# A change to a kernel

A Trainium2 kernel in raw Bass. Each change is traced through the code before it is run; then its result is given, and at the end why.

## The inputs

From the reference program:

~~~python
D_MODEL = 2048
BATCH = 1
SEQ = 512
DEPTH = 1
CTX_LEN = 256
GRID_W = 64
W_CONV = 1024
CONV_K = 3
SSM_H = 16
SSM_P = 64
W_SSM = 1024
SSM_G = W_SSM // SSM_H
W_FFT = 1024
FFT_GROUPS = 4
FFT_GW = W_FFT // FFT_GROUPS
N_BRANCH = 3
RMS_EPS = 1e-6
U_OFF = 4 * W_CONV
IN_WIDTH = 4 * W_CONV + 2 * W_SSM + 2 * W_FFT + N_BRANCH * D_MODEL
kernel_name = "hybrid_conv_s5_fnet_parallel_dit_block"
_drawn_inputs = setup_inputs
def setup_inputs(seed: int = 0) -> dict:
    key = jax.random.key(seed)
    ks = jax.random.split(key, 26)
    f32 = jnp.float32
    nrm = lambda k, shape, std: jax.random.normal(k, shape, f32) * std
    inp = {}
    inp['x'] = nrm(ks[0], (BATCH, SEQ, D_MODEL), 1.0)
    inp['c'] = nrm(ks[1], (BATCH, D_MODEL), 1.0)
    inp['ctx'] = nrm(ks[2], (BATCH, CTX_LEN, D_MODEL), 1.0)
    inp['c_ctx'] = nrm(ks[3], (D_MODEL,), 1.0)
    inp['w_ada'] = nrm(ks[4], (DEPTH, D_MODEL, 3 * D_MODEL), 0.5 * D_MODEL ** -0.5)
    inp['b_ada'] = nrm(ks[5], (DEPTH, 3 * D_MODEL), 0.01)
    inp['g_pre'] = 1.0 + nrm(ks[6], (DEPTH, D_MODEL), 0.02)
    inp['g_post'] = 1.0 + nrm(ks[7], (DEPTH, D_MODEL), 0.02)
    inp['w_in'] = nrm(ks[8], (DEPTH, D_MODEL, IN_WIDTH), D_MODEL ** -0.5)
    inp['conv_w'] = nrm(ks[9], (DEPTH, CONV_K, W_CONV), CONV_K ** -0.5)
    inp['ssm_lam_re'] = -0.5 + nrm(ks[10], (DEPTH, 2, SSM_G, SSM_P), 0.01)
    inp['ssm_lam_im'] = (math.pi * jnp.arange(SSM_P, dtype=f32)
                         + nrm(ks[11], (DEPTH, 2, SSM_G, SSM_P), 0.01))
    inp['ssm_log_dt'] = jax.random.uniform(ks[12], (DEPTH, 2, SSM_G), f32,
                                           minval=math.log(1e-3), maxval=math.log(1e-1))
    inp['ssm_b_re'] = nrm(ks[13], (DEPTH, 2, SSM_G, SSM_P, SSM_H), (2 * SSM_H) ** -0.5)
    inp['ssm_b_im'] = nrm(ks[14], (DEPTH, 2, SSM_G, SSM_P, SSM_H), (2 * SSM_H) ** -0.5)
    inp['ssm_c_re'] = nrm(ks[15], (DEPTH, 2, SSM_G, SSM_H, SSM_P), SSM_P ** -0.5)
    inp['ssm_c_im'] = nrm(ks[16], (DEPTH, 2, SSM_G, SSM_H, SSM_P), SSM_P ** -0.5)
    inp['ssm_d'] = nrm(ks[17], (DEPTH, W_SSM), 1.0)
    inp['glu_wa'] = nrm(ks[18], (DEPTH, W_SSM, W_SSM), W_SSM ** -0.5)
    inp['glu_wb'] = nrm(ks[19], (DEPTH, W_SSM, W_SSM), W_SSM ** -0.5)
    inp['fourier_w'] = nrm(ks[20], (DEPTH, W_FFT, W_FFT), W_FFT ** -0.5)
    inp['proj_a'] = nrm(ks[21], (DEPTH, W_CONV, D_MODEL), W_CONV ** -0.5)
    inp['proj_b'] = nrm(ks[22], (DEPTH, W_SSM, D_MODEL), W_SSM ** -0.5)
    inp['proj_c'] = nrm(ks[23], (DEPTH, W_FFT, D_MODEL), W_FFT ** -0.5)
    inp['w_out'] = nrm(ks[24], (DEPTH, D_MODEL, D_MODEL), D_MODEL ** -0.5)
    return inp
def setup_inputs(seed=0):
    import zlib
    import numpy as np
    out = dict(_drawn_inputs(seed))
    spreads = {}
    factors = {'ctx': 64.0,
     'c_ctx': 64.0,
     'b_ada': 4.727,
     'g_pre': 5.057,
     'g_post': 67.201,
     'ssm_lam_re': 64.0,
     'ssm_lam_im': 37.824,
     'ssm_log_dt': 44.936,
     'ssm_b_re': 55.168,
     'ssm_b_im': 54.864,
     'ssm_c_re': 54.632,
     'ssm_c_im': 52.896,
     'ssm_d': 4.103,
     'glu_wa': 3.598,
     'glu_wb': 5.848,
     'proj_b': 3.57,
     'fourier_w': 2.997,
     'proj_c': 2.998}
    for name, (base, spread) in spreads.items():
        noise = np.random.default_rng([zlib.crc32(name.encode()), seed]).standard_normal(out[name].shape)
        drawn = base * np.exp(spread * noise) if base else spread * noise
        out[name] = __import__('jax').numpy.asarray(drawn.astype(out[name].dtype))
    for name, factor in factors.items():
        out[name] = (out[name] * factor).astype(out[name].dtype)
    return out
~~~

## The kernel

This version passes the check below. Parts that the changes do not touch are left out, as marked.

~~~python
import math
import numpy as np
import concourse.bass as bass
from concourse import mybir
F32 = mybir.dt.float32
F32R = mybir.dt.float32r
I32 = mybir.dt.int32
ALU = mybir.AluOpType
ACT = mybir.ActivationFunctionType
D = 2048
T = 512
TC = 256
GRID = 64
W = 1024
H, P, G = 16, 64, 64
FG, FGW = 4, 256
EPS = 1e-6
KD, KW = D // 128, W // 128
TT, CT = T // 128, TC // 128
L = 8
NC, NX = TC // L, T // L
NQ = NC + NX
TU = TC + T
GB = 128 // H
NB = G // GB
PB = GB // 2
COL = dict(xa=0, ba=W, ca=2 * W, za=3 * W, u=4 * W, zb=5 * W, f=6 * W, zc=7 * W, gl=8 * W)
NSLOT = 4
TAB = 2 * (L + 1) * 2 * GB + 2 * 2 * GB * H
GC = 256
UNIT = 8
V_BADA, V_GPRE, V_CONV, V_C, V_CC, V_END = 0, 32, 48, 72, 88, 104
class Count:
    def __init__(self, eng, sem):
        self.eng, self.sem, self.n, self.added = eng, sem, 0, 0
    def add(self, ins):
        ins.then_inc(self.sem, 1)
        self.n = self.n + 1
        self.added += 1
        return self.n
    def wait(self, n=None):
        self.eng.wait_ge(self.sem, self.n if n is None else n)
    def link(self, ins):
        self.add(ins)
        self.wait()
def repeat(eng, n, body, counts=(), peel=0):
    starts = [c.n for c, _ in counts]
    for i in range(peel):
        body(i)
    if peel < n:
        with eng.Fori(peel, n) as i:
            for (c, per), s in zip(counts, starts):
                c.n = i * per + s
            body(i)
    for (c, per), s in zip(counts, starts):
        c.n = s + n * per
def sl(i, size):
    return bass.ds(i * size, size)
def program(nc, x, c, ctx, c_ctx, w_ada, b_ada, g_pre, g_post, w_in, conv_w, lam_re, lam_im, log_dt,
# ... lines 60 to 66 left out
    def at(name, shape, off, dt=F32):
        n = int(np.prod(shape[1:])) * 4
        assert off + n <= top, (name, off, n, top)
        return nc.alloc_sbuf_tensor_at(name, shape, dt, offset=off)
    class Region:
        def __init__(self, start):
            self.p = start
        def __call__(self, name, shape, dt=F32):
            t = at(name, shape, self.p, dt)
            self.p += int(np.prod(shape[1:])) * 4
            self.p = (self.p + 31) // 32 * 32
            return t
# ... lines 79 to 81 left out
    cs = keep("cs", [128, KD, 2])
# ... lines 83 to 87 left out
    wslot = keep("wslot", [128, NSLOT, UNIT * 128])
    hx_at = keep.p
    wlo = at("wlo", [128, NSLOT, UNIT * 128], wslot_at, F32R)
# ... lines 91 to 93 left out
    whi = keep("whi", [128, 2, UNIT * 128], F32R)
# ... lines 95 to 109 left out
    V = r("V", [128, 2, GB, L * H])
    t1 = r("t1", [128, GB * (L + 1) * H * 2])
    Cp = r("Cp", [128, 2, GB, (L + 1) * H])
    VT = r("VT", [128, 2, GB, 128])
    Z = at("Z", [128, 2, 2, PB, NQ], r.p - 2 * GB * 128 * 4)
    M = r("M", [128, GB, 128])
    Tl = r("Tl", [16, GB, 15 * H])
    U = r("U", [128, GB, NQ])
    S = r("S", [128, 2, 2, PB, NQ])
    PH = r("PH", [128, 2, 2, PB, NQ])
    X = r("X", [128, 2, PB, 2, NX])
# ... lines 121 to 153 left out
    ZN = r("ZN", [128, 7, 2, P])
# ... lines 155 to 172 left out
    gsig = r("gsig", [128, T])
    gtm1 = r("gtm1", [128, T])
    gtm2 = r("gtm2", [128, T])
# ... lines 176 to 179 left out
    ones = r("ones", [128, 128])
    pp = at("pp", [128, 2, TT, FGW], r.p)
    gwt = r("gwt", [128, 4, GC])
    gacc = r("gacc", [128, GC])
# ... lines 184 to 186 left out
    GG = r("GG", [128, D])
# ... lines 188 to 190 left out
    gate_dram = nc.dram_tensor("gate_dram", (128, D), F32, kind="Internal").ap()
    tab_dram = nc.dram_tensor("tab_dram", (128, NB * TAB), F32, kind="Internal").ap()
    fw_dram = nc.dram_tensor("fw_dram", (W, W), F32, kind="Internal").ap()
    u_dram = nc.dram_tensor("u_dram", (128, NB * TU), F32, kind="Internal").ap()
    y_dram = nc.dram_tensor("y_dram", (128, NB * T), F32, kind="Internal").ap()
    ss = nc.alloc_psum_tensor("ss", [128, 4, 512], F32)
    ac = nc.alloc_psum_tensor("ac", [128, 4, 512], F32)
    sem = nc.alloc_semaphore
    ada_in, u_out, gw_in = ([sem(f"{name}{i}") for i in range(n)]
                            for name, n in (("ada_in", 4), ("u_out", 2), ("gw_in", 4)))
    w_in_s = [sem(f"w_in{i}") for i in range(NSLOT)]
    ac_free = [sem(f"ac_free{i}") for i in range(4)]
# ... lines 203 to 211 left out
    m_in, x_done, y_ps, y_pre, ph_done, sig_done, bc2, fw_out, hc_done = map(
        sem, "m_in x_done y_ps y_pre ph_done sig_done bc2 fw_out hc_done".split())
    zeroed, y128_ps, mix_done, tab_out, tab_in, u_in, us_done, y_out, y_in = map(
        sem, "zeroed y128_ps mix_done tab_out tab_in u_in us_done y_out y_in".split())
    ht_done, hh_done, w_hi, w_lo, hit_done, hl_done, hs_done, b2_done, ba_done = map(
        sem, "ht_done hh_done w_hi w_lo hit_done hl_done hs_done b2_done ba_done".split())
    ml_done, o_free, gate_used, gate_out, a_done, m_done, ge_in, ge_th, gl_sig = map(
        sem, "ml_done o_free gate_used gate_out a_done m_done ge_in ge_th gl_sig".split())
    gl_done, pw_done, p_cp, p_ps, dft_in, zc_sig, gb_ps, gg_done, gp_in = map(
        sem, "gl_done pw_done p_cp p_ps dft_in zc_sig gb_ps gg_done gp_in".split())
# ... lines 222 to 226 left out
    def ph_merge(branch, mat):
        return (KD // 4, lambda i: [q for j in range(4) for q in
                                    win(COL["gl"] + branch * D, (i, 4, j)) + [(mat, 0, 0, (i, 4, j))]])
# ... lines 230 to 234 left out
    stream = [ph_u, ph_conv, ph_merge(0, proj_a), ph_glu, ph_merge(1, proj_b), ph_f, ph_fw, ph_merge(2, proj_c)]
    U0, A0 = [0], [0]
    ACCS = (4, 4, 8, 12, 8, 4, 8, 8)
# ... lines 238 to 240 left out
    MIX = FG
    def freed(eng, k, i, a):
        eng.wait_ge(ac_free[a % 4], i * (ACCS[k] // 4) + ((A0[k] + a) // 4 + 1
                                                         + (MIX if k >= 6 and a % 4 < 2 else 0)))
    def unit(k, i, j):
        per = len(stream[k][1](0)) if k < 8 else 8
        return i * per + (U0[k] + j), (U0[k] + j) % NSLOT, \
            i * (per * 16 // NSLOT) + ((U0[k] + j) // NSLOT + 1) * 16
# ... lines 249 to 251 left out
    def _(sp):
# ... lines 253 to 258 left out
        def ada_unit(n):
            q, k = n // 4, n % 4
            col = D + q * 512 if q < 4 else (q - 4) * 512
            if n >= 4:
                sp.wait_ge(ada_used, n - 3)
            sp.dma_start(ring[:, n % 4], w_ada[k * 512:(k + 1) * 512, col:col + 512]
                         .rearrange("(k p) c -> p k c", p=128)).then_inc(ada_in[n % 4], 16)
# ... lines 266 to 283 left out
        assert not others
        def gate_loads(br, i, j):
            if j == 0 and (br or not isinstance(i, int)):
                col = i * GC + (br * 4 - 1) * GC
                if not isinstance(col, int):
                    sp.compute_val(col * 4)
                sp.wait_ge(gate_used, i * KD + br * 4 * KD)
                sp.dma_start(gate_dram[:, bass.ds(i * GC + (br * 4 - 1) * GC, GC)], gacc[:, :]).then_inc(gate_out, 16)
            if j == 0 and br == 0 and isinstance(i, int):
                sp.wait_ge(a_done, NB)
                y_store(NB - 1)
                sp.wait_ge(y_out, 16 * L * NB)
                sp.wait_ge(y_ps, NB)
                sp.dma_start(yin[:, :], y_dram[:, :]).then_inc(y_in, 16)
            for r in range(4 * j, 4 * j + 4):
                if not isinstance(i, int):
                    sp.compute_val((i * GC + (2 * D + br * 4 * GC)) * 4)
                if br or not isinstance(i, int) or r > 3:
                    sp.wait_ge(gate_used, i * KD + (br * 4 * KD + r - 3))
                sp.dma_start(gwt[:, r % 4, :],
                             w_ada[r * 128:(r + 1) * 128, bass.ds(i * GC + (2 * D + br * 4 * GC), GC)])\
                    .then_inc(gw_in[r % 4], 16)
        def u_store(i, j):
            if not isinstance(i, int):
                sp.compute_val((i * 2 + j) * (TU * 4))
            sp.wait_ge(ac_free[2 * j], i + 1)
            sp.dma_start(u_dram[:, bass.ds((i * 2 + j) * TU, TU)], uS[:, j, :]).then_inc(u_out[j], 16)
        def tab_load(b):
            if not isinstance(b, int):
                sp.compute_val(b * (TAB * 4))
                sp.wait_ge(cp_done, b)
            sp.dma_start(tab[:, :], tab_dram[:, bass.ds(b * TAB, TAB)]).then_inc(tab_in, 16)
        def u_load(b):
            for l in range(L):
                if not isinstance(b, int):
                    sp.compute_val((b * TU + l * NQ) * 4)
                    sp.wait_ge(y_ps, b)
                    sp.wait_ge(us_done, b)
                sp.dma_start(U[H * l:H * l + H, :, :],
                             u_dram.rearrange("(g h) n -> h g n", h=H)[:, :, bass.ds(b * TU + l * NQ, NQ)])\
                    .then_inc(u_in, 16)
        def y_store(b):
            for l in range(L):
                if not isinstance(b, int):
                    sp.compute_val((b * T + l * NX) * 4)
                sp.wait_ge(y_pre, b + 1)
                sp.dma_start(y_dram.rearrange("(g h) n -> h g n", h=H)[:, :, bass.ds(b * T + l * NX, NX)],
                             ys[H * l:H * l + H, :, :]).then_inc(y_out, 16)
# ... lines 332 to 343 left out
        for k, (turns, units) in enumerate(stream):
            per = len(units(0))
            def body(i):
                if k == 1 and not (isinstance(i, int) and i == 0):
                    tab_load(i)
                for j, (mat, row, col, (ii, m, jj)) in enumerate(units(i)):
                    u = i * per + (U0[k] + j)
                    s = (U0[k] + j) % NSLOT
                    cc = (ii * m + jj) * 128 + col
                    if not isinstance(cc, int):
                        sp.compute_val(cc * 4)
                    if not isinstance(u, int) or u >= NSLOT:
                        sp.wait_ge(w_used, u - (NSLOT - 1))
                    cc = (ii * m + jj) * 128 + col
                    sp.dma_start(wslot[:, s, :].rearrange("p (k c) -> p k c", k=UNIT),
                                 mat[row:row + 1024, bass.ds(cc, 128)]
                                 .rearrange("(k p) c -> p k c", p=128)).then_inc(w_in_s[s], 16)
                    if k == 0 and j % 2 and not (isinstance(i, int) and i == 0):
                        u_store(i - 1, j // 2)
                    if k == 1 and j == 1 and isinstance(i, int) and i == 0:
                        u_store(KW // 2 - 1, 0)
                        u_store(KW // 2 - 1, 1)
                        sp.wait_ge(tab_out, 16 * TAB_STORES)
                        for q in range(2):
                            sp.wait_ge(u_out[q], 8 * NB)
                        sp.wait_ge(w_used, U0[1])
                        tab_load(0)
                        u_load(0)
                    if k == 1 and j == 3 and not (isinstance(i, int) and i == 0):
                        u_load(i)
                        y_store(i - 1)
                    if k == 5 and j == 2 and isinstance(i, int):
                        sp.wait_ge(gate_used, D // GC * KD)
                        sp.dma_start(gate_dram[:, D - GC:D], gacc[:, :]).then_inc(gate_out, 16)
                    if k in (2, 4) and j % 3 == 2:
                        gate_loads(k // 2 - 1, i, j // 3)
# ... lines 380 to 386 left out
            if k == 5:
                sp.wait_ge(fw_out, 32 * FG)
                sp.wait_ge(w_used, U0[5])
                sp.dma_start(dftw[:, :, :], dft_w.rearrange("(k p) c -> p k c", p=128)).then_inc(dft_in, 16)
                sp.dma_start(dftt[:, :, :, :], dft_t.rearrange("a (k p) c -> p a k c", p=128)).then_inc(dft_in, 16)
        for cb in range(4):
            for j in range(8):
# ... lines 394 to 398 left out
                if cb == 0 and j == 3:
                    sp.wait_ge(w_used, U0[-1])
                    sp.wait_ge(gate_out, 16 * (D // GC))
                    sp.dma_start(grow[0:1, :], g_post[0:1, :]).then_inc(gp_in, 16)
                    sp.dma_start(baro[0:1, :], b_ada[0:1, 2 * D:3 * D]).then_inc(gp_in, 16)
# ... lines 404 to 413 left out
    def _(pool):
        st = Count(pool, pool_s)
        g = nc.gpsimd
        st.link(g.memset(ident[:, :], 0.0))
        g.affine_select(out=ident[:, :], in_=ident[:, :], compare_op=ALU.not_equal, fill=1.0, base=0,
                        pattern=[[-1, 128]], channel_multiplier=1).then_inc(id_done, 1)
        pool.wait_ge(pw_tab, 6)
        for k in range(KD):
            pool.wait_ge(hh_done, k + 1)
            g.tensor_tensor(hxl[:, k, :], htmp[:, k % 3, 0:T], hxh[:, k, :].bitcast(F32), ALU.subtract)\
                .then_inc(h_done, 1)
        def lo(k, i, j):
            u, s, _ = unit(k, i, j)
            pool.wait_ge(w_hi, u + 1)
            g.tensor_tensor(wlo[:, s, :], wslot[:, s, :], whi[:, (U0[k] + j) % 2, :].bitcast(F32), ALU.subtract)\
                .then_inc(w_lo, 1)
        def conv_turn(b):
            if not (isinstance(b, int) and b == 0):
                pool.wait_ge(x_done, b)
            re, im = (PH[:, ri].rearrange("p d l q -> p (d l) q") for ri in range(2))
            n, lev = 1, 0
# ... lines 435 to 449 left out
                    lo(1, b, 2)
                if lev == 6:
                    lo(1, b, 3)
            last.then_inc(ph_done, 1)
            for j in range(4, 10):
                lo(1, b, j)
        for j in range(2):
            lo(0, 0, j)
        for i in range(KW // 2):
            for j in range(2, 6):
                lo(0, i, j)
        pool.wait_ge(w_used, U0[1])
        g.memset(PH[:, 0, :, :, 0:1].rearrange("p d l q -> p (d l) q"), 1.0)
        st.link(g.memset(PH[:, 1, :, :, 0:1].rearrange("p d l q -> p (d l) q"), 0.0))
        repeat(pool, NB, conv_turn, [(st, 13)], peel=1)
        def gate_tile(br, i, r):
            n = i * KD + (br * 4 * KD + r)
            pool.wait_ge(gw_in[r % 4], i * 64 + (br * 256 + r // 4 * 16 + 16))
            scale = cs[:, r, 0:1].to_broadcast([128, GC])
            if r == 0:
                if br or not isinstance(i, int):
                    pool.wait_ge(gate_out, i * 16 + br * 64)
                g.tensor_tensor(gacc[:, :], gwt[:, 0, :], scale, ALU.mult).then_inc(gate_used, 1)
            else:
                st.link(g.tensor_tensor(gwt[:, r % 4, :], gwt[:, r % 4, :], scale, ALU.mult))
                pool.wait_ge(gate_used, n)
                g.tensor_tensor(gacc[:, :], gacc[:, :], gwt[:, r % 4, :], ALU.add).then_inc(gate_used, 1)
        def merge_turn(k):
            def body(i):
                for j in range(4):
                    lo(k, i, 3 * j + 2)
                    lo(k, i, 3 * j + 3)
                    for r in (0, 1):
                        gate_tile(k // 2 - 1, i, 4 * j + r)
                    lo(k, i, 3 * j + 4)
                    for r in (2, 3):
                        gate_tile(k // 2 - 1, i, 4 * j + r)
            return body
        pool.wait_ge(y_ps, NB)
        pool.wait_ge(a_done, NB)
        g.memset(ones[:, :], 1.0)
        for k in range(2, 9):
            turns = stream[k][0] if k < 8 else 4
            per = len(stream[k][1](0)) if k < 8 else 8
            if k in (2, 4):
                repeat(pool, turns, merge_turn(k), [(st, KD - 1)], peel=(1 if k == 2 else 0))
            elif k < 8:
                repeat(pool, turns, lambda i: [lo(k, i, j) for j in range(2, per + 2)])
            else:
                repeat(pool, turns - 1, lambda i: [lo(k, i, j) for j in range(2, per + 2)])
                for j in range(2, per):
                    lo(k, turns - 1, j)
    @blk.tensor
    def _(pe):
        mm, tr = nc.tensor.matmul, nc.tensor.transpose
        pe.wait_ge(id_done, 1)
        pe.wait_ge(vec_in, 96)
        tr(ss[:, 0, 0:V_END], vrow[:, :], ident[0:V_END, 0:V_END])
        tr(ss[:, 1, 0:G], drow[:, :, :].rearrange("n l h -> n (l h)"), ident[0:G, 0:G]).then_inc(vec_ps, 1)
        pe.wait_ge(cs_done, 1)
        def ada_half(h):
            for q in range(4 * h, 4 * h + 4):
                if q >= 4:
                    pe.wait_ge(row_cp, q - 3)
                for k in range(4):
                    n = 4 * q + k
                    pe.wait_ge(ada_in[n % 4], 16 * (n // 4 + 1))
                    for j in range(4):
                        last = mm(ac[0:2, q % 4, :], cs[:, 4 * k + j, :], ring[:, n % 4, j, :],
                                  start=(k == 0 and j == 0), stop=(k == 3 and j == 3))
                    last.then_inc(ada_used, 1)
        def cols_half(h):
            pe.wait_ge(row_cp, 4 * h + 4)
            for k in range(KD):
                n = h * KD + k
                last = tr(ss[:, 0, 2 * n:2 * n + 2], rows[:, n * 128:(n + 1) * 128], ident[0:2, 0:2])
            last.then_inc(col_ps, 1)
# ... lines 527 to 561 left out
        def product(k, i, j, nu, a, rhs):
            bank = a % 4
            mix = MIX if k >= 6 and bank < 2 else 0
            if A0[k] + a >= 4 or not isinstance(i, int) or i:
                pe.wait_ge(ac_free[bank], i * (ACCS[k] // 4) + ((A0[k] + a) // 4 + mix))
            for v in range(nu):
                u, s, arrived = unit(k, i, j + v)
                h = (U0[k] + j + v) % 2
                pe.wait_ge(w_hi, u + 1)
                for q in range(UNIT):
                    w = whi[:, h, q * 128:(q + 1) * 128]
                    xh, xl = rhs(v * UNIT + q)
                    mm(ac[:, bank, :], w, xh, start=(v == 0 and q == 0), stop=False)
                    mm(ac[:, bank, :], w, xl, start=False, stop=False)
                pe.wait_ge(w_lo, u + 1)
                for q in range(UNIT):
                    last = mm(ac[:, bank, :], wlo[:, s, q * 128:(q + 1) * 128], rhs(v * UNIT + q)[0],
                              start=False, stop=(v == nu - 1 and q == UNIT - 1))
                last.then_inc(w_used, 1)
        def u_turn(i):
            for j in range(2):
                for a in (2 * j, 2 * j + 1):
                    n = i * 4 + a
                    if a >= 4 or not isinstance(n, int) or n >= 4:
                        pe.wait_ge(ac_free[a], i)
                for v in range(2):
                    u, s, _ = unit(0, i, 2 * j + v)
                    pe.wait_ge(w_hi, u + 1)
                    for q in range(UNIT):
                        n = v * UNIT + q
# ... lines 592 to 599 left out
                        mm(ac[:, 2 * j + 1, 0:TC], w, hcl[:, n, :], start=False, stop=False)
                    pe.wait_ge(w_lo, u + 1)
                    for q in range(UNIT):
                        n = v * UNIT + q
# ... lines 604 to 609 left out
        def conv_turn(b):
# ... lines 611 to 640 left out
            for g in range(GB):
# ... lines 642 to 644 left out
                last = mm(o, Cp[:, 1, g, 0:L * H], X[:, 1, g // 2, g % 2, :], start=False, stop=True)
            last.then_inc(y_ps, 1)
        repeat(pe, NB, conv_turn, peel=1)
        def merge(k, ready):
            def body(i):
                for j in range(4):
                    product(k, i, 3 * j, 2, 2 * j, xs_of)
                    if j == 0:
                        pe.wait_ge(*ready)
                    product(k, i, 3 * j + 2, 1, 2 * j + 1, ba_of)
            repeat(pe, KD // 4, body)
        merge(2, (hs_done, KW))
        def glu_turn(i):
            for j in range(4):
                product(3, i, 4 * j, 2, 3 * j, xs_of)
                if j == 0:
                    pe.wait_ge(b2_done, KW)
                for w in range(2):
                    product(3, i, 4 * j + 2 + w, 1, 3 * j + 1 + w, b2_of)
        repeat(pe, KW // 4, glu_turn)
        merge(4, (ba_done, KW))
        def f_turn(i):
            for j in range(4):
                product(5, i, 2 * j, 2, j, xs_of)
# ... lines 669 to 672 left out
        def channels(gr):
            if gr >= 2:
                pe.wait_ge(p_cp, gr - 1)
            pair = ss[:, gr % 2 * 2:gr % 2 * 2 + 2, :].rearrange("p b (t c) -> p (b t) c", c=FGW)
            for t in range(TT):
                for q in range(2):
                    kk = 2 * gr + q
                    last = mm(pair[:, t, :], fT[:, kk * T + t * 128:kk * T + (t + 1) * 128], dftw[:, q, :],
                              start=(q == 0), stop=(q == 1))
            last.then_inc(p_ps, 1)
        channels(0)
        for gr in range(FG):
# ... lines 685 to 691 left out
            for a in range(2):
                pe.wait_ge(ac_free[a], A0[6] // 4 + gr)
                for t in range(TT):
                    last = mm(ac[:, a, :], pp[:, gr % 2, t, a * 128:(a + 1) * 128], dftt[:, a, t, :],
                              start=(t == 0), stop=(t == TT - 1))
                last.then_inc(pw_done, 1)
        def fw_turn(i):
            for j in range(4):
                product(6, i, 3 * j, 2, 2 * j, xs_of)
                if j == 0:
                    pe.wait_ge(mix_done, 1)
                product(6, i, 3 * j + 2, 1, 2 * j + 1, b2_of)
        repeat(pe, KW // 4, fw_turn)
        merge(7, (ba_done, 2 * KW))
        for cb in range(4):
# ... lines 707 to 709 left out
            for j in range(8):
                u, s, _ = unit(8, cb, j)
                pe.wait_ge(w_hi, u + 1)
                pe.wait_ge(w_lo, u + 1)
                if cb == 0:
                    pe.wait_ge(ml_done, 2 * j + 2)
                for t in range(TT):
                    if j == 0 and cb == 0:
                        pe.wait_ge(ac_free[t], A0[8] // 4 + (MIX if t < 2 else 0))
                    if j == 0 and cb > 1:
                        pe.wait_ge(o_free, 4 * (cb - 2) + t + 1)
                    for q in range(2):
                        kk = 2 * j + q
# ... lines 723 to 742 left out
    def _(act):
        st = Count(act, act_s)
# ... lines 745 to 748 left out
        def rows_half(h):
            for q in range(4 * h, 4 * h + 4):
                act.wait_ge(ada_used, 4 * q + 4)
                cp(rows[:, q * 512:(q + 1) * 512], ac[0:2, q % 4, :]).then_inc(row_cp, 1)
# ... lines 753 to 779 left out
        def hi(k, i, j):
            u, s, arrived = unit(k, i, j)
            if k or j > 1 or not isinstance(i, int) or i:
                act.wait_ge(w_used, u - 1)
            act.wait_ge(w_in_s[s], arrived)
            cp(whi[:, (U0[k] + j) % 2, :], wslot[:, s, :]).then_inc(w_hi, 1)
        for k in range(KD):
            act.wait_ge(ht_done, k + 1)
# ... lines 788 to 792 left out
        def u_turn(i):
            for j in range(2):
                hi(0, i, 2 * j + 2)
                hi(0, i, 2 * j + 3)
                act.wait_ge(w_used, i * 4 + (2 * j + 2))
                if not (isinstance(i, int) and i == 0):
                    act.wait_ge(u_out[j], i * 16)
                places = lambda q: q.rearrange("p (c l) -> p l c", l=L)
                o = uS[:, j, :].rearrange("p (l c) -> p l c", c=NQ)
                cp(o[:, :, 0:NC], places(ac[:, 2 * j + 1, 0:TC])).then_inc(ac_free[2 * j + 1], 1)
                act.wait_ge(ac_free[2 * j + 1], i + 1)
                cp(o[:, :, NC:NQ], places(ac[:, 2 * j, :])).then_inc(ac_free[2 * j], 1)
# ... lines 805 to 866 left out
        repeat(act, NB, conv_turn, peel=1)
# ... lines 868 to 874 left out
        def merge(k):
            def body(i):
                for j in range(4):
                    hi(k, i, 3 * j + 2)
                    hi(k, i, 3 * j + 3)
                    act.wait_ge(w_used, i * 12 + (U0[k] + 3 * j + 2))
                    if j:
                        freed(act, k, i, 2 * j - 1)
                    elif not isinstance(i, int) or i:
                        freed(act, k, i - 1, 7)
                    a(gsig[:, :], ac[:, (2 * j) % 4, :], ACT.Sigmoid).then_inc(ac_free[(2 * j) % 4], 1)
                    hi(k, i, 3 * j + 4)
                    if k == 2 and j % 2:
                        act.wait_ge(ge_in, i * 2 + (j + 1) // 2)
                        a(gtm1[:, :], gtm1[:, :], ACT.Tanh, scale=math.sqrt(2.0 / math.pi)).then_inc(ge_th, 1)
            repeat(act, KD // 4, body, peel=1)
        merge(2)
        def glu_turn(i):
            for j in range(4):
                hi(3, i, 4 * j + 2)
                hi(3, i, 4 * j + 3)
                act.wait_ge(w_used, i * 16 + (U0[3] + 4 * j + 2))
                if j or not isinstance(i, int) or i:
                    act.wait_ge(gl_done, i * 4 + j)
                a(gsig[:, :], ac[:, (3 * j) % 4, :], ACT.Sigmoid).then_inc(gl_sig, 1)
                hi(3, i, 4 * j + 4)
                hi(3, i, 4 * j + 5)
                act.wait_ge(w_used, i * 16 + (U0[3] + 4 * j + 4))
                a(gtm1[:, :], ac[:, (3 * j + 2) % 4, :], ACT.Sigmoid).then_inc(ac_free[(3 * j + 2) % 4], 1)
# ... lines 904 to 908 left out
        def f_turn(i):
            for j in range(4):
                hi(5, i, 2 * j + 2)
                hi(5, i, 2 * j + 3)
                act.wait_ge(w_used, i * 8 + (U0[5] + 2 * j + 2))
                cp(fT[:, bass.ds(i * (4 * T) + j * T, T)], ac[:, j, :]).then_inc(ac_free[j], 1)
# ... lines 915 to 931 left out
        def fw_turn(i):
            for j in range(4):
                hi(6, i, 3 * j + 2)
                hi(6, i, 3 * j + 3)
                act.wait_ge(w_used, i * 12 + (U0[6] + 3 * j + 2))
                if j:
                    freed(act, 6, i, 2 * j - 2)
                elif not isinstance(i, int) or i:
                    freed(act, 6, i - 1, 6)
                a(gsig[:, :], ac[:, (2 * j) % 4, :], ACT.Sigmoid).then_inc(zc_sig, 1)
                hi(6, i, 3 * j + 4)
# ... lines 943 to 946 left out
        for cb in range(4):
# ... lines 948 to 964 left out
    def _(dve):
        st = Count(dve, dve_s)
        v = nc.vector
        tt, ts_, stt, cpy = v.tensor_tensor, v.tensor_scalar, v.scalar_tensor_tensor, v.tensor_copy
        link = st.link
# ... lines 970 to 977 left out
        MAGIC = 1.5 * 2.0 ** 23
        def nearest(o, i, scale):
            link(ts_(o, i, scale, MAGIC, ALU.mult, ALU.add))
            link(ts_(o, o, MAGIC, None, ALU.subtract))
# ... lines 982 to 1038 left out
        def square(re, im, s, t):
            link(tt(s, re, re, ALU.mult))
            link(tt(t, im, im, ALU.mult))
            link(tt(im, re, im, ALU.mult))
            link(tt(re, s, t, ALU.subtract))
            link(ts_(im, im, 2.0, None, ALU.mult))
        for _ in range(3):
# ... lines 1046 to 1080 left out
        for n in range(6):
# ... lines 1082 to 1085 left out
            tt(PWr[:, n + 1, :], PWr[:, n + 1, :], a0, ALU.subtract)
            ts_(PWi[:, n + 1, :], a1, 2.0, None, ALU.mult).then_inc(pw_tab, 1)
            dve.wait_ge(pw_tab, n + 1)
        dve.wait_ge(brw_done, 1)
# ... lines 1090 to 1093 left out
        dve.wait_ge(act_s, 6)
        ts_(small[:, 40:46], small[:, 32:38], 1.0 / D, EPS, ALU.mult, ALU.add).then_inc(var_done, 1)
        dve.wait_ge(var_done, 1)
        def rsqrt(n, rt):
            dve.wait_ge(rt_done, rt)
            s40, s46, s52 = small[:, 40:40 + n], small[:, 46:46 + n], small[:, 52:52 + n]
            link(v.reciprocal(s52, s46))
            link(tt(s46, s52, s52, ALU.mult))
            link(tt(s46, s46, s40, ALU.mult))
            link(ts_(s46, s46, -0.5, 1.5, ALU.mult, ALU.add))
            return tt(s52, s52, s46, ALU.mult)
# ... lines 1105 to 1114 left out
        def context_lo(k):
            dve.wait_ge(hh_done, k + 1)
            tt(hcl[:, k, :], htmp[:, k % 3, T:TU], hch[:, k, :].bitcast(F32), ALU.subtract).then_inc(hc_done, 1)
        for k in range(KD):
            dve.wait_ge(h_ps, k + 1)
# ... lines 1120 to 1130 left out
        def powers(dst, A, e0, n, rev, b, d, T1, T2, tmp):
            shape = [128, GB, n, H]
            cols = slice(d * 8, d * 8 + 8)
            es = slice(e0, e0 + n)
            br, bi = (A_[:, es, cols].rearrange("p e g -> p g e").unsqueeze(3).to_broadcast(shape) for A_ in A)
            o = dst.rearrange("p g (m h) -> p g m h", h=H)
            if rev:
                o, tmp = o[:, :, ::-1, :], tmp[:, :, ::-1, :]
            w1, w2 = (q.unsqueeze(2).to_broadcast(shape) for q in (T1, T2))
            tt(o, br, w1, ALU.mult)
            return tt(tmp, bi, w2, ALU.mult), o
        def conv_turn(b):
            dyn = not isinstance(b, int)
            dve.wait_ge(bc2, b + 1)
            if dyn or b:
                dve.wait_ge(k_ps, b)
                dve.wait_ge(y_ps, b)
            for d in range(2):
                tmp = t1[:, d * 1152:d * 1152 + 1024].rearrange("p (g m h) -> p g m h", g=GB, m=L)
# ... lines 1150 to 1167 left out
            dve.wait_ge(cp_done, b + 1)
            dve.wait_ge(w_used, b * 8 + (U0[1] + 4))
            freed(dve, 1, b, 0)
            tt(cv[:, :], ac[:, 1, :], xas[:, :], ALU.mult).then_inc(ac_free[1], 1)
            freed(dve, 1, b, 1)
            dve.wait_ge(u_in, b * (16 * L) + 16 * L)
# ... lines 1174 to 1205 left out
            P_, S_ = (lambda ri: g3(PH[:, ri])[:, :, w]), (lambda ri: g3(S[:, ri])[:, :, w])
# ... lines 1207 to 1226 left out
            last.then_inc(t_add, 1)
            dve.wait_ge(w_used, b * 8 + (U0[1] + 8))
            dve.wait_ge(sig_done, b + 1)
            tt(cy[:, :], cy[:, :], ac[:, 2, :], ALU.mult).then_inc(ac_free[2], 1)
            tt(sg[:, :], sg[:, :], ac[:, 3, :], ALU.mult).then_inc(ac_free[3], 1)
            freed(dve, 1, b, 2)
            freed(dve, 1, b, 3)
            tt(Abr[:, sl(b, T)], cy[:, :], sg[:, :], ALU.mult).then_inc(a_done, 1)
            dve.wait_ge(y_ps, b + 1)
            dve.wait_ge(us_done, b + 1)
            yo = ys[:, :, :].rearrange("p g c -> p (g c)")
            tt(yo, yo, ss[:, 0, :], ALU.add).then_inc(y_pre, 1)
        st.add(cpy(vcv[:, :].rearrange("p (b k) -> p k b", k=3),
                   vecs[:, V_CONV:V_CONV + 24].rearrange("p (k b) -> p k b", k=3)))
        st.wait()
        dve.wait_ge(w_used, U0[1])
        dve.wait_ge(tab_out, 16 * TAB_STORES)
        for j in range(2):
            dve.wait_ge(u_out[j], 8 * NB)
        repeat(dve, NB, conv_turn, [(st, CONV_STEPS)], peel=1)
        dve.wait_ge(a_done, NB)
        dve.wait_ge(y_pre, NB)
        dve.wait_ge(y_ps, NB)
        dve.wait_ge(m_in, 128 * NB)
        dve.wait_ge(y_out, 16 * L * NB)
        for n in range(KW):
            src = Abr[:, sl(n, T)]
            dve.wait_ge(hit_done, n + 1)
            tt(bal[:, n, :], src, hit[:, n % 4, :].bitcast(F32), ALU.subtract).then_inc(hl_done, 1)
            cpy(bah[:, n, :], src).then_inc(hs_done, 1)
        dve.wait_ge(y_in, 16)
        def split(hi, lo, src=gt[:, :]):
            link(cpy(hi, src))
            return tt(lo, src, hi.bitcast(F32), ALU.subtract)
        by_place = lambda q: q.rearrange("p (c l) -> p l c", l=L)
        def gelu_in(b):
            y = yin[:, bass.ds(b * T, T)].rearrange("p (l c) -> p l c", c=NX)
            o = by_place(gtm1[:, :])
            link(tt(o, y, y, ALU.mult))
            link(ts_(gtm1[:, :], gtm1[:, :], 0.044715, 1.0, ALU.mult, ALU.add))
            tt(o, o, y, ALU.mult).then_inc(ge_in, 1)
        def gelu_out(b):
            y = yin[:, bass.ds(b * T, T)].rearrange("p (l c) -> p l c", c=NX)
            dve.wait_ge(ge_th, b + 1)
            link(stt(by_place(gt[:, :]), by_place(gtm1[:, :]), 1.0, y, ALU.add, ALU.mult))
            link(ts_(gt[:, :], gt[:, :], 0.5, None, ALU.mult))
            o = b2nd[:, bass.ds(b, 1), :, :].rearrange("p a h t -> p (a h) t")
            split(o[:, 0, :], o[:, 1, :]).then_inc(b2_done, 1)
        def merge(k, br):
            def body(i):
                for j in range(4):
                    o = mT[:, bass.ds(i * (4 * T) + j * T, T)]
                    freed(dve, k, i, 2 * j)
                    dve.wait_ge(w_used, i * 12 + (U0[k] + 3 * j + 3))
                    free = ac_free[(2 * j + 1) % 4]
                    if br and (j or not isinstance(i, int) or i):
                        dve.wait_ge(m_done, i * 4 + (16 * (br - 1) + j))
                    tt(o if br == 0 else gtm2[:, :], ac[:, (2 * j + 1) % 4, :], gsig[:, :], ALU.mult)\
                        .then_inc(free, 1)
                    if br == 0 and j % 2:
                        gelu_in(i * 2 + j // 2)
                        gelu_out(i * 2 + j // 2)
                    if br:
                        freed(dve, k, i, 2 * j + 1)
                        tt(o if br == 1 else gt[:, :], o, gtm2[:, :], ALU.add).then_inc(m_done, 1)
                    if br == 2:
                        dve.wait_ge(m_done, i * 4 + (16 + j + 1))
                        n = bass.ds(i * 4 + j, 1)
                        split(mhi[:, n, :].rearrange("p a t -> p (a t)"),
                              mlo[:, n, :].rearrange("p a t -> p (a t)")).then_inc(ml_done, 1)
            repeat(dve, KD // 4, body, [(st, (10, 0, 4)[br])], peel=(1 if br == 1 else 0))
        merge(2, 0)
        freed(dve, 2, 3, 5)
        freed(dve, 2, 3, 7)
        def glu_turn(i):
            for j in range(4):
                za, wa, wb = ((3 * j + q) % 4 for q in range(3))
                dve.wait_ge(gl_sig, i * 4 + (j + 1))
                dve.wait_ge(w_used, i * 16 + (U0[3] + 4 * j + 4))
                tt(gtm2[:, :], ac[:, za, :], gsig[:, :], ALU.mult).then_inc(ac_free[za], 1)
                freed(dve, 3, i, 3 * j + 2)
                tt(gtm1[:, :], ac[:, wa, :], gtm1[:, :], ALU.mult).then_inc(ac_free[wa], 1)
                freed(dve, 3, i, 3 * j)
                freed(dve, 3, i, 3 * j + 1)
                tt(gt[:, :], gtm1[:, :], gtm2[:, :], ALU.mult).then_inc(gl_done, 1)
                dve.wait_ge(gl_done, i * 4 + (j + 1))
                n = bass.ds(i * 4 + j, 1)
                split(bah[:, n, :].rearrange("p a t -> p (a t)"),
                      bal[:, n, :].rearrange("p a t -> p (a t)")).then_inc(ba_done, 1)
        repeat(dve, KW // 4, glu_turn, [(st, 4)])
        merge(4, 1)
        v.memset(p128[:, :, :], 0.0)
        dve.wait_ge(dft_in, 32)
        dve.wait_ge(gate_out, 16 * (D // GC))
        v.memset(pp[:, :, :, 128:129].rearrange("p a t c -> p (a t) c"), 0.0).then_inc(zeroed, 1)
        for gr in range(FG):
            dve.wait_ge(ac_free[0], A0[6] // 4 + gr + 1)
            dve.wait_ge(pw_done, 2 * gr + 2)
            link(tt(gt[:, :], ac[:, 1, :], gsig[:, :], ALU.add))
            tt(gtm2[:, :], gsig[:, :], ac[:, 1, :], ALU.subtract).then_inc(ac_free[1], 1)
            split(b2nd[:, 2 * gr, 0, :], b2nd[:, 2 * gr, 1, :])
            dve.wait_ge(ac_free[1], A0[6] // 4 + gr + 1)
            link(split(b2nd[:, 2 * gr + 1, 0, :], b2nd[:, 2 * gr + 1, 1, :], gtm2[:, :]))
        dve.wait_ge(y128_ps, 1)
        for gr in range(FG):
            link(cpy(gt[0:1, :], ss[32 * gr:32 * gr + 1, 0, :]))
            last = split(b2nd[0:1, 2 * gr + 1, 0, :], b2nd[0:1, 2 * gr + 1, 1, :], gt[0:1, :])
            if gr < FG - 1:
                link(last)
        last.then_inc(mix_done, 1)
        def fw_turn(i):
            for j in range(4):
                zc, fw = (2 * j) % 4, (2 * j + 1) % 4
                dve.wait_ge(zc_sig, i * 4 + (j + 1))
                tt(gtm2[:, :], ac[:, zc, :], gsig[:, :], ALU.mult).then_inc(ac_free[zc], 1)
                freed(dve, 6, i, 2 * j)
                dve.wait_ge(w_used, i * 12 + (U0[6] + 3 * j + 3))
                tt(gt[:, :], ac[:, fw, :], gtm2[:, :], ALU.mult).then_inc(ac_free[fw], 1)
                freed(dve, 6, i, 2 * j + 1)
                n = bass.ds(i * 4 + j, 1)
                split(bah[:, n, :].rearrange("p a t -> p (a t)"),
                      bal[:, n, :].rearrange("p a t -> p (a t)")).then_inc(ba_done, 1)
        repeat(dve, KW // 4, fw_turn, [(st, 4)])
        merge(7, 2)
        flat = ss[:, :, :].rearrange("p q c -> p (q c)")
        dve.wait_ge(gb_ps, 1)
        cpy(GG[:, :], flat).then_inc(gg_done, 1)
        dve.wait_ge(gg_done, 1)
        dve.wait_ge(gpr_ps, 1)
        tt(GG[:, :], GG[:, :], flat, ALU.mult).then_inc(gg_done, 1)
        dve.wait_ge(gg_done, 2)
        for cb in range(4):
            for t in range(TT):
                dve.wait_ge(sq_done, 4 * cb + t + 1)
                w = slice(cb * 512, cb * 512 + 512)
                tt(Og[:, t, w], (ac, ss)[cb % 2][:, t, :], GG[:, w], ALU.mult).then_inc(o_free, 1)
        link(v.tensor_reduce(small[:, 40:44], ssq[:, :].rearrange("p (t c) -> p t c", t=TT),
                             mybir.AxisListType.X, ALU.add))
        ts_(small[:, 40:44], small[:, 40:44], 1.0 / D, EPS, ALU.mult, ALU.add).then_inc(var_done, 1)
        dve.wait_ge(var_done, 2)
        link(rsqrt(4, 2))
        dve.wait_ge(o_free, 4 * TT)
        dve.wait_ge(xr_in, 64)
        for t in range(TT):
            for h in range(2):
                o = Og[:, t, h * D // 2:(h + 1) * D // 2]
                stt(o, o, small[:, 52 + t:53 + t], xr[:, t, h * D // 2:(h + 1) * D // 2], ALU.mult, ALU.add)\
                    .then_inc(o_done, 1)
    block.__exit__(None, None, None)
EXTRAS = (5, 6, 8, 9, 11, 13, 15, 17, 19, 21)
CONV_STEPS = 9
TAB_STORES = 2 * (L + 1) + 2
NAMES = ['x', 'c', 'ctx', 'c_ctx', 'w_ada', 'b_ada', 'g_pre', 'g_post', 'w_in', 'conv_w', 'ssm_lam_re',
         'ssm_lam_im', 'ssm_log_dt', 'ssm_b_re', 'ssm_b_im', 'ssm_c_re', 'ssm_c_im', 'ssm_d', 'glu_wa', 'glu_wb',
         'fourier_w', 'proj_a', 'proj_b', 'proj_c', 'w_out']
def fourier_tables():
    k = np.arange(FGW)
    w = 2 * np.pi * (np.outer(k, k) % FGW) / FGW
    dft_w = np.concatenate([np.cos(w)[:, 0:FGW // 2 + 1], np.sin(w)[:, 1:FGW // 2]], 1) / np.sqrt(FGW)
    k = np.arange(T)
    w = 2 * np.pi * (np.outer(k, k) % T) / T
    dft_t = np.stack([np.cos(w), -np.sin(w)]) / np.sqrt(T)
    return dft_w.astype(np.float32), dft_t.astype(np.float32)
def kernel(**inputs):
# ... lines 1391 to 1398 left out
    for name, a in arrays.items():
        args.append(nc.dram_tensor(name, a.shape, mybir.dt.from_np(a.dtype), kind="ExternalInput").ap())
    args.append(nc.dram_tensor("out", (1, T, D), F32, kind="ExternalOutput").ap())
# ... lines 1402 to 1405 left out
~~~

## The check

Each version is built for the chip and then run in the instruction-level simulator with its race detector on. The run must end, and the outputs must be finite and agree with the reference within bounds. A version can fail by a data race, a semaphore race, a deadlock, NaN or inf, wrong values, a read of memory that it has not written, or a refusal by the build. The simulator fills memory that was never written with NaN and refuses most reads of bytes that still belong to an earlier tile.

## Change 1, to the kernel above

~~~diff
--- before.py
+++ after.py
@@ -462,43 +462,9 @@
         g.memset(PH[:, 0, :, :, 0:1].rearrange("p d l q -> p (d l) q"), 1.0)
         st.link(g.memset(PH[:, 1, :, :, 0:1].rearrange("p d l q -> p (d l) q"), 0.0))
         repeat(pool, NB, conv_turn, [(st, 13)], peel=1)
-        def gate_tile(br, i, r):
-            n = i * KD + (br * 4 * KD + r)
-            pool.wait_ge(gw_in[r % 4], i * 64 + (br * 256 + r // 4 * 16 + 16))
-            scale = cs[:, r, 0:1].to_broadcast([128, GC])
-            if r == 0:
-                if br or not isinstance(i, int):
-                    pool.wait_ge(gate_out, i * 16 + br * 64)
-                g.tensor_tensor(gacc[:, :], gwt[:, 0, :], scale, ALU.mult).then_inc(gate_used, 1)
-            else:
-                st.link(g.tensor_tensor(gwt[:, r % 4, :], gwt[:, r % 4, :], scale, ALU.mult))
-                pool.wait_ge(gate_used, n)
-                g.tensor_tensor(gacc[:, :], gacc[:, :], gwt[:, r % 4, :], ALU.add).then_inc(gate_used, 1)
-        def merge_turn(k):
-            def body(i):
-                for j in range(4):
-                    lo(k, i, 3 * j + 2)
-                    lo(k, i, 3 * j + 3)
-                    for r in (0, 1):
-                        gate_tile(k // 2 - 1, i, 4 * j + r)
-                    lo(k, i, 3 * j + 4)
-                    for r in (2, 3):
-                        gate_tile(k // 2 - 1, i, 4 * j + r)
-            return body
         pool.wait_ge(y_ps, NB)
         pool.wait_ge(a_done, NB)
         g.memset(ones[:, :], 1.0)
-        for k in range(2, 9):
-            turns = stream[k][0] if k < 8 else 4
-            per = len(stream[k][1](0)) if k < 8 else 8
-            if k in (2, 4):
-                repeat(pool, turns, merge_turn(k), [(st, KD - 1)], peel=(1 if k == 2 else 0))
-            elif k < 8:
-                repeat(pool, turns, lambda i: [lo(k, i, j) for j in range(2, per + 2)])
-            else:
-                repeat(pool, turns - 1, lambda i: [lo(k, i, j) for j in range(2, per + 2)])
-                for j in range(2, per):
-                    lo(k, turns - 1, j)
     @blk.tensor
     def _(pe):
         mm, tr = nc.tensor.matmul, nc.tensor.transpose
@@ -1254,12 +1220,28 @@
             dve.wait_ge(hit_done, n + 1)
             tt(bal[:, n, :], src, hit[:, n % 4, :].bitcast(F32), ALU.subtract).then_inc(hl_done, 1)
             cpy(bah[:, n, :], src).then_inc(hs_done, 1)
-        dve.wait_ge(y_in, 16)
+        def lo(k, i, j):
+            u, s, _ = unit(k, i, j)
+            dve.wait_ge(w_hi, u + 1)
+            tt(wlo[:, s, :], wslot[:, s, :], whi[:, (U0[k] + j) % 2, :].bitcast(F32), ALU.subtract)\
+                .then_inc(w_lo, 1)
+        def gate_tile(br, i, r):
+            n = i * KD + (br * 4 * KD + r)
+            dve.wait_ge(gw_in[r % 4], i * 64 + (br * 256 + r // 4 * 16 + 16))
+            if r == 0:
+                if br or not isinstance(i, int):
+                    dve.wait_ge(gate_out, i * 16 + br * 64)
+                ts_(gacc[:, :], gwt[:, 0, :], cs[:, 0, 0:1], None, ALU.mult).then_inc(gate_used, 1)
+            else:
+                dve.wait_ge(gate_used, n)
+                stt(gacc[:, :], gwt[:, r % 4, :], cs[:, r, 0:1], gacc[:, :], ALU.mult, ALU.add)\
+                    .then_inc(gate_used, 1)
         def split(hi, lo, src=gt[:, :]):
             link(cpy(hi, src))
             return tt(lo, src, hi.bitcast(F32), ALU.subtract)
         by_place = lambda q: q.rearrange("p (c l) -> p l c", l=L)
         def gelu_in(b):
+            dve.wait_ge(y_in, 16)
             y = yin[:, bass.ds(b * T, T)].rearrange("p (l c) -> p l c", c=NX)
             o = by_place(gtm1[:, :])
             link(tt(o, y, y, ALU.mult))
@@ -1276,6 +1258,14 @@
             def body(i):
                 for j in range(4):
                     o = mT[:, bass.ds(i * (4 * T) + j * T, T)]
+                    lo(k, i, 3 * j + 2)
+                    if br < 2:
+                        for r in (0, 1):
+                            gate_tile(br, i, 4 * j + r)
+                    lo(k, i, 3 * j + 3)
+                    if br < 2:
+                        for r in (2, 3):
+                            gate_tile(br, i, 4 * j + r)
                     freed(dve, k, i, 2 * j)
                     dve.wait_ge(w_used, i * 12 + (U0[k] + 3 * j + 3))
                     free = ac_free[(2 * j + 1) % 4]
@@ -1283,6 +1273,7 @@
                         dve.wait_ge(m_done, i * 4 + (16 * (br - 1) + j))
                     tt(o if br == 0 else gtm2[:, :], ac[:, (2 * j + 1) % 4, :], gsig[:, :], ALU.mult)\
                         .then_inc(free, 1)
+                    lo(k, i, 3 * j + 4)
                     if br == 0 and j % 2:
                         gelu_in(i * 2 + j // 2)
                         gelu_out(i * 2 + j // 2)
@@ -1294,16 +1285,21 @@
                         n = bass.ds(i * 4 + j, 1)
                         split(mhi[:, n, :].rearrange("p a t -> p (a t)"),
                               mlo[:, n, :].rearrange("p a t -> p (a t)")).then_inc(ml_done, 1)
-            repeat(dve, KD // 4, body, [(st, (10, 0, 4)[br])], peel=(1 if br == 1 else 0))
+            repeat(dve, KD // 4, body, [(st, (10, 0, 4)[br])], peel=(1 if br < 2 else 0))
+        dve.wait_ge(w_lo, U0[2] + 2)
         merge(2, 0)
         freed(dve, 2, 3, 5)
         freed(dve, 2, 3, 7)
         def glu_turn(i):
             for j in range(4):
                 za, wa, wb = ((3 * j + q) % 4 for q in range(3))
+                lo(3, i, 4 * j + 2)
+                lo(3, i, 4 * j + 3)
                 dve.wait_ge(gl_sig, i * 4 + (j + 1))
+                tt(gtm2[:, :], ac[:, za, :], gsig[:, :], ALU.mult).then_inc(ac_free[za], 1)
+                lo(3, i, 4 * j + 4)
+                lo(3, i, 4 * j + 5)
                 dve.wait_ge(w_used, i * 16 + (U0[3] + 4 * j + 4))
-                tt(gtm2[:, :], ac[:, za, :], gsig[:, :], ALU.mult).then_inc(ac_free[za], 1)
                 freed(dve, 3, i, 3 * j + 2)
                 tt(gtm1[:, :], ac[:, wa, :], gtm1[:, :], ALU.mult).then_inc(ac_free[wa], 1)
                 freed(dve, 3, i, 3 * j)
@@ -1315,6 +1311,10 @@
                       bal[:, n, :].rearrange("p a t -> p (a t)")).then_inc(ba_done, 1)
         repeat(dve, KW // 4, glu_turn, [(st, 4)])
         merge(4, 1)
+        def f_turn(i):
+            for j in range(2, 10):
+                lo(5, i, j)
+        repeat(dve, KW // 4, f_turn)
         v.memset(p128[:, :, :], 0.0)
         dve.wait_ge(dft_in, 32)
         dve.wait_ge(gate_out, 16 * (D // GC))
@@ -1337,11 +1337,14 @@
         def fw_turn(i):
             for j in range(4):
                 zc, fw = (2 * j) % 4, (2 * j + 1) % 4
+                lo(6, i, 3 * j + 2)
+                lo(6, i, 3 * j + 3)
                 dve.wait_ge(zc_sig, i * 4 + (j + 1))
                 tt(gtm2[:, :], ac[:, zc, :], gsig[:, :], ALU.mult).then_inc(ac_free[zc], 1)
                 freed(dve, 6, i, 2 * j)
                 dve.wait_ge(w_used, i * 12 + (U0[6] + 3 * j + 3))
                 tt(gt[:, :], ac[:, fw, :], gtm2[:, :], ALU.mult).then_inc(ac_free[fw], 1)
+                lo(6, i, 3 * j + 4)
                 freed(dve, 6, i, 2 * j + 1)
                 n = bass.ds(i * 4 + j, 1)
                 split(bah[:, n, :].rearrange("p a t -> p (a t)"),
@@ -1349,13 +1352,18 @@
         repeat(dve, KW // 4, fw_turn, [(st, 4)])
         merge(7, 2)
         flat = ss[:, :, :].rearrange("p q c -> p (q c)")
+        for j in range(2, 8):
+            lo(8, 0, j)
         dve.wait_ge(gb_ps, 1)
         cpy(GG[:, :], flat).then_inc(gg_done, 1)
         dve.wait_ge(gg_done, 1)
+        lo(8, 0, 8)
         dve.wait_ge(gpr_ps, 1)
         tt(GG[:, :], GG[:, :], flat, ALU.mult).then_inc(gg_done, 1)
         dve.wait_ge(gg_done, 2)
         for cb in range(4):
+            for j in range(2 if cb else 9, 10 if cb < 3 else 8):
+                lo(8, cb, j)
             for t in range(TT):
                 dve.wait_ge(sq_done, 4 * cb + t + 1)
                 w = slice(cb * 512, cb * 512 + 512)
~~~

### Trace

1. Diff hunks in order.
   - Pool: `gate_tile`, `merge_turn` and the `for k in range(2, 9)` loop go. With them go all Pool `lo` calls for streams 2 to 8 and their `w_lo` increments. `g.memset(ones[:, :], 1.0)` becomes Pool's last instruction.
   - DVE: gains `lo` (reads `wslot`, `whi`; writes `wlo`; increments `w_lo`) and `gate_tile` (reads `gwt`, `cs`; writes `gacc`; increments `gate_used`). `dve.wait_ge(y_in, 16)` moves into `gelu_in`.
   - DVE `merge`: three `lo` and four gate tiles per `j`. Peel becomes 1 for br 0. `dve.wait_ge(w_lo, U0[2] + 2)` comes first.
   - `glu_turn`: four `lo`; the `gtm2` product moves ahead of the `w_used` wait.
   - A new `f_turn`; `lo` in `fw_turn`; `lo(8, ...)` around the GG work and the output loop.

2. Are all units converted once? Conv's printed Pool code ends with `for j in range(4, 10)`. With 8 units per turn, j = 8, 9 are the next turn's first two, so after conv `w_lo` reaches U0[2]+2. DVE merge covers 2..4, 5..7, 8..10, 11..13 per 12-unit turn. Glu covers 2..17 of 16, f 2..9 of 8, fw 2..13 of 12. Stream 8 turn 0 covers 2..7, then 8, then 9. Turns 1 and 2 cover 2..9, and turn 3 covers 2..7. No gap or repeat. The handover on `w_lo` from Pool to DVE is ordered by the added wait.

3. Can `lo` overwrite something in use? `hi` waits `w_used` at u-1, so unit u-4, the last owner of `wlo` slot u%4, has been used. `hi(u+2)` waits `w_used` at u+1, and PE marks unit u used only after `pe.wait_ge(w_lo, u + 1)`, so `lo(u)` has finished with `whi`. SP refills `wslot` only after `w_used` reaches u-3. These hold for any unit.

4. Does merge lock up? First turn, j = 0:
   - SP loads units 0, 1, 2 and gates 0..3, then unit 3. DVE does lo 2, gates 0, 1, then lo 3. That needs `hi` 3, hence `w_used` U0+2: units 0, 1, whose `wlo` Pool made.
   - Act then sigmoids bank 0. DVE's wait for U0+3 is met by unit 2. lo 4 needs `hi` 4, hence U0+3, also met.
   - Middle, j = 1: SP's gate 7 waits `gate_used` 4, done at j = 0, before unit 6 is loaded. lo 5, gates 4, 5, lo 6 (units 3, 4 used) proceed. `product` for bank 0 at a = 4 wants 3 frees, and Act gave the third at j = 0.
   - j = 3: lo 12 needs SP past gate 15, which waits `gate_used` 12, complete after j = 2.
   So merge moves.

5. Are the gate tiles sound? r = 0 in turn 1 waits `gate_out` 16. SP's store waits `gate_used` 16 and sits after unit 14, the one lo(.., 2) needs. For br 1, i 0 the wait is 64, after four stores. The last turn ends at `gate_used` 128, which SP's j = 2 store in stream 5 awaits. The in-place `stt` waits `gate_used` n, covering its read-after-write. It has SBUF tensors with a `[128,1]` fp32 scalar, which the Vector engine takes. The slot r%4 refill waits for tile r-4.

6. Is `yin` read too early after the move? `gelu_in` still opens with the wait and is its first reader here. SP issues that load before the first `gwt` loads. Keeping the old wait ahead of lo 2 was therefore unnecessary for this data. The dynamic link counts also agree: br 0 has 2 + 2 + 1 per gelu pair, twice per turn, giving 10. The new calls use no `link`.

7. Glu, j = 0: `gl_sig` follows Act's wait for U0+2, so `ac[:, za]` is finished before the moved product reads it. Act's `hi` 4 and 5 need units 2, 3 used, and their `lo` precedes. At j = 1 bank 0 (a = 4) was freed by that product. `freed(3, i, 3j)` still guards `gtm2`. No cycle appears.

8. F and fw: `f_turn` needs only Act's `hi` and PE's use. The p128 memset simply comes later. In `fw_turn`, lo 3j+4 follows `zc_sig`, which Act signals before `hi` 3j+4. Closed on the printed lines.

9. Tail: lo(8, 0, 2..7) supplies the first output block. Blocks 2 and 3 wait on `o_free` of blocks 0 and 1, produced by earlier DVE iterations. Act's order in the tail and PE's gb work are left out, so their exact interleaving cannot be checked.

10. What did the removed Pool block order besides its own data? `g.memset(ones[:, :], 1.0)` carries no `then_inc`. Formerly Pool's later `lo` instructions incremented `w_lo`, and PE waited on those counts, which put a Pool signal after the memset on the path to every later consumer. Now no Pool instruction follows it and nothing increments for it. The preceding waits on `y_ps` and `a_done` only delay its start. The new DVE increments of `w_lo` know nothing of Pool's memset, and `dve.wait_ge(w_lo, U0[2] + 2)` is met by increments Pool issued before it.

11. Who reads `ones`? The name is a [128, 128] tile. `gb_ps` and `gpr_ps` bracket PE products that fill all of `ss` with rows broadcast from `grow` and `baro`, so a matmul with `ones` is the natural reader; those PE lines are left out. No printed DVE or SP line reads it. Whichever engine does, if not Pool itself, no semaphore can carry the memset's completion to it. The Trainium skill's architecture overview says engines run in parallel and synchronise only through semaphores, so the long elapsed time gives no order. The memset likely lands in time and the values may be right, but the race detector judges order, not timing.

12. Weighing: unit counts, slots, gates and banks all close in steps 2 to 9. The one open fault is the orphaned memset, present on every schedule. It should be reported as an unordered Pool write against a later read of `ones`. The remaining doubt is the unseen reader. The forecast is a data race.

Verdict before the run: it fails with a data race (chance of passing: 14 in 100).

### Result

The version failed with a data race.

~~~text
RaceCondition: Single-core race (core 0)
READ(ones_135) without proper synchronization with prior op WRITE(ones_135) which is Pool instruction #444, but this READ is only synchronized with Pool instructions through #443.
Prior Instruction I-1946 :  PL Memset wait:S[a_done]>=8 out=[dt.float32@ones_135_set:[[128, 128], [1, 128]]] mode=Const constant=1065353216 
Current Instruction I-5806 :  PE Matmult wait:S[gp_in]>=48 out=[dt.float32@ss_set:[[2048, 128], [1, 512]]] in=[dt.float32@gpart_142_set:[[2048, 128], [1, 512]], dt.float32@ones_135_set:[[128, 128], [1, 128]]] start_tensor_calc=True stop_tensor_calc=False tile_size=(128, 128) tile_position=(0, 0) 
~~~

## Trying a fix

Step 10 found it: the `ones` memset is Pool #444, while PE's I-5806, waiting `gp_in>=48`, is ordered only through Pool #443. A completion signal on the memset and a PE wait ahead of every merge product suffice; the p128 memset still precedes `zeroed`, so it needs nothing.

~~~diff
--- before.py
+++ after.py
@@ -214,4 +214,5 @@
     zeroed, y128_ps, mix_done, tab_out, tab_in, u_in, us_done, y_out, y_in = map(
         sem, "zeroed y128_ps mix_done tab_out tab_in u_in us_done y_out y_in".split())
+    ones_set = sem("ones_set")
     ht_done, hh_done, w_hi, w_lo, hit_done, hl_done, hs_done, b2_done, ba_done = map(
         sem, "ht_done hh_done w_hi w_lo hit_done hl_done hs_done b2_done ba_done".split())
@@ -465,5 +466,5 @@
         pool.wait_ge(y_ps, NB)
         pool.wait_ge(a_done, NB)
-        g.memset(ones[:, :], 1.0)
+        g.memset(ones[:, :], 1.0).then_inc(ones_set, 1)
     @blk.tensor
     def _(pe):
@@ -620,4 +621,5 @@
                     product(k, i, 3 * j + 2, 1, 2 * j + 1, ba_of)
             repeat(pe, KD // 4, body)
+        pe.wait_ge(ones_set, 1)
         merge(2, (hs_done, KW))
         def glu_turn(i):
~~~

PE now passes the memset's completion before stream 2, so the later matmul reads ordered data. The memset needs only `y_ps` and `a_done` at NB; PE has issued its last `y_ps` increment by then, and DVE raises `a_done` without needing stream 2, so no cycle appears. One more semaphore is taken; the left-out allocations make its total uncertain, though 256 exist. The main risk is a second fault in the partly hidden tail, yet the printed `lo` and `o_free` order there closes. Chance of passing: 87 in 100.

The patched version passed the check.

The run confirms that the signal on the memset and PE's wait close the race, and that no second fault shows in the simulator (the patched version was not run on a chip). The patch cures the fault and keeps the change whole. PE waits earlier than the reported read requires; a wait before the final `for cb in range(4):` would likely serve too, the reading lines being left out. It costs one semaphore.

## Why change 1 failed

The rule is in the message and in the Trainium skill's architecture overview: engines run in parallel and synchronise only through semaphores. In the passing kernel the memset had no increment of its own either. Pool then went on to `lo` for streams 2 to 8, each with `.then_inc(w_lo, 1)`, and PE's `pe.wait_ge(w_lo, u + 1)` counted those later Pool signals.

On a chip nothing guarantees the order either. The memset starts once conv ends and PE's read comes streams later, so it would likely land in time (not run); harm is possible but not shown.

The trace in hindsight. Steps 10 and 11 decided it: the memset lost every later Pool signal, and the reader is on another engine.

Step 4 is false where it says bank 0 at a = 4 "wants 3 frees, and Act gave the third". Nothing printed clears `ac_free`. Stream 0 frees each bank 4 times and conv 8 times, so the wait is for 13 and Act's free at j = 0 is the thirteenth. The conclusion stands.

Step 11's products "broadcast from `grow` and `baro`" were a guess about left-out lines: the reported Matmult takes `gpart_142` and `ones_135`. The result settles the reader: PE. The pass of the patched version settles the doubts of step 9 in the simulator.

Step 1 is too wide where it gives `merge` four gate tiles per `j`: `if br < 2:` leaves them out of `merge(7, 2)`.

To carry over. When the later work of one engine moves to another, check each read or write left on the old queue that has no increment of its own: its order may have come only from increments on the instructions that moved away.
